# A change to a kernel

A Trainium2 kernel in Tile. Each change is traced through the code before it is run; then its result is given, and at the end why.

## The inputs

From the reference program:

~~~python
D_MODEL = 1024
BATCH = 1
SEQ = 512
DEPTH = 2
D_MIX = D_MODEL
D_SGU = D_MIX // 2
SGU_GROUPS = 4
SGU_GROUP_DIM = D_SGU // SGU_GROUPS
CHUNK = 128
D_ATTN = D_MIX - D_SGU
N_HEADS = 4
HEAD_DIM = D_ATTN // N_HEADS // 2
V_HEAD_DIM = 2 * HEAD_DIM
ROT_DIM = HEAD_DIM // 4
ROPE_THETA = 500000.0
Q_BLOCK = 128
D_FF = 2816
CONV_WIDTH = 3
EPS = 1e-6
D_IN = 2 * D_SGU + 3 * D_ATTN
kernel_name = "hybrid_sgu_diffattn_convffn"
_first_inputs = setup_inputs
_narrow_inputs = setup_inputs
~~~

The reference program's inputs, by name, type and shape:

~~~text
x: float32 [1, 512, 1024]
positions: int32 [1, 512]
attn_norm: float32 [2, 1024]
w_in: float32 [2, 1024, 2560]
sgu_v_norm: float32 [2, 512]
sgu_w_spatial: float32 [2, 4, 128, 128]
sgu_b_spatial: float32 [2, 4, 128]
lambda_q1: float32 [2, 64]
lambda_k1: float32 [2, 64]
lambda_q2: float32 [2, 64]
lambda_k2: float32 [2, 64]
subln_gain: float32 [2, 128]
w_out: float32 [2, 1024, 1024]
ffn_norm: float32 [2, 1024]
w_up: float32 [2, 1024, 5632]
conv_w: float32 [2, 3, 5632]
conv_b: float32 [2, 5632]
w_down: float32 [2, 2816, 1024]
final_norm: float32 [1024]
~~~

## The kernel

This version passes the check below. Parts that the changes do not touch are left out, as marked.

~~~python
# ... lines 1 to 5 stand in the diff
from concourse import mybir
from concourse._compat import with_exitstack
from concourse.masks import make_identity
F32 = mybir.dt.float32
F32R = mybir.dt.float32r
I32 = mybir.dt.int32
AF = mybir.ActivationFunctionType
ALU = mybir.AluOpType
PSUM = bass.MemoryType.PSUM
P = 128
S = 512
D = 1024
KD = D // P
NT = S // P
DEPTH = 2
D_SGU = 512
NG = 4
NH = 4
HD = 64
ROT = 16
HALF = ROT // 2
D_FF = 2816
NF = D_FF // P
# ... lines 29 to 34 stand in the diff
C_LN = C_FN + DEPTH * KD
C_CW = C_LN + KD
C_CB = C_CW + DEPTH * 2 * NF * 3
C_SL = C_CB + DEPTH * 2 * NF
C_VN = C_SL + DEPTH
N_PAR = C_VN + DEPTH * NG
def _pieces():
    out, rest = [], 2.0 * math.pi
    for _ in range(4):
        e = math.floor(math.log2(rest))
        q = 2.0 ** (e - 11)
        c = math.floor(rest / q) * q
        out.append(c)
        rest -= c
    return out
TWO_PI = _pieces()
MAGIC = 1.5 * 2.0**23
@with_exitstack
def trunk(ctx: ExitStack, tc, a, out):
    nc = tc.nc
# ... lines 55 to 62 stand in the diff
    ps_mm = pool("ps_mm", 4, space=PSUM)
    ps_sc = pool("ps_sc", 2, space=PSUM)
    ps_tr = pool("ps_tr", 2, space=PSUM)
    def slot(name):
        return sp.tile([P, S], F32R, tag="s", name=name)
    def fslot(name):
        return sp.tile([P, S], F32, tag="s", name=name)
    def tmp(name, n=S):
        return tp.tile([P, 514], F32, tag="t", name=name)[:, :n]
    def mm_bank(name):
        return ps_mm.tile([P, S], F32, tag="mm", name=name)
# ... lines 74 to 90 stand in the diff
        specs += [a["w_out"][l, c] for c in range(8)]
        for half in range(2):
            lo = 0 if half == 0 else FF_SPLIT[0] // 2
            hi = lo + FF_SPLIT[half] // 2
            specs += [a["w_up"][l, c] for c in range(4 * lo, 4 * hi)]
            for c in range(4):
                w = a["w_dn%d" % half][l, c]
                specs += [w[:, k * 256 : min(k + 4, FF_SPLIT[half]) * 256] for k in range(0, FF_SPLIT[half], 4)]
    loaded = []
    AHEAD = 2
    def block(i):
# ... lines 102 to 122 stand in the diff
    nxt = [0]
    def next_block():
        nxt[0] += 1
        return block(nxt[0] - 1)
    def feat_step(banks, x, w, col, first, last):
        (xh, xl), (h, lo) = x, w
        for j, b in enumerate(banks):
            c = slice(col + j * P, col + j * P + P)
            mm(b, h[:, c], xh, start=first, stop=False)
            mm(b, h[:, c], xl, start=False, stop=False)
            mm(b, lo[:, c], xh, start=False, stop=last)
    def feat_gemm(banks, xs):
        for k, x in enumerate(xs):
            if k % 4 == 0:
                w = next_block()
            feat_step(banks, x, w, k % 4 * 256, k == 0, k == len(xs) - 1)
            yield
    def tok_gemm(banks, xs):
        for k, (xh, xl) in enumerate(xs):
            if k % 4 == 0:
                h, lo = next_block()
            c = slice(k % 4 * 256, (k % 4 + 1) * 256)
            last = k == len(xs) - 1
            for t in range(NT):
                ts = slice(t * P, (t + 1) * P)
                o = banks[t // 2][:, t % 2 * 256 : t % 2 * 256 + 256]
                mm(o, xh[:, ts], h[:, c], start=k == 0 and t % 2 == 0, stop=False)
                mm(o, xh[:, ts], lo[:, c], start=False, stop=False)
                mm(o, xl[:, ts], h[:, c], start=False, stop=last and t % 2 == 1)
# ... lines 152 to 175 stand in the diff
        T = lambda n: sm.tile([P, W], F32, tag=n, name=n, bufs=1)
        r = T("rr")
        v.tensor_tensor(
            out=r.rearrange("p (t f) -> p t f", f=HALF),
            in0=posf.unsqueeze(2).to_broadcast([P, NT, HALF]),
            in1=invf.unsqueeze(1).to_broadcast([P, NT, HALF]),
            op=ALU.mult,
        )
        def turns(name, unit):
            k = T(name)
            v.tensor_scalar(k, r, 1.0 / (2.0 * math.pi) / unit, MAGIC, op0=ALU.mult, op1=ALU.add)
            v.tensor_scalar(k, k, MAGIC, unit, op0=ALU.subtract, op1=ALU.mult)
# ... lines 188 to 208 left out
        v.tensor_scalar(cs, cs, -1.0, math.pi / 2, op0=ALU.mult, op1=ALU.add)
        sn = T("sn")
        nc.scalar.activation(sn, r, AF.Sin)
        nc.scalar.activation(cs, cs, AF.Sin)
        for nm, src, dst, fill in (("c", cs, CT, 1.0), ("s", sn, ST, 0.0)):
            wide = tp.tile([P, 514], F32, tag="t", name=f"wide{nm}")[:, :S]
            nc.gpsimd.memset(wide, fill)
            w5 = wide.rearrange("p (t c x f) -> p t c x f", t=NT, c=2, f=HALF)
            s3 = src.rearrange("p (t f) -> p t f", f=HALF)
            for c in range(2):
                if nm == "c":
                    v.tensor_copy(w5[:, :, c, 0, :], s3)
# ... lines 221 to 230 stand in the diff
        t = sm.tile([P, n], F32, tag=f"rt{n}", name=f"{name}t", bufs=2)
        v = nc.vector
        v.tensor_scalar(y.bitcast(I32), x.bitcast(I32), -0.5, 1597463007.0, op0=ALU.mult, op1=ALU.add)
        v.tensor_scalar(x, x, -0.5, None, op0=ALU.mult)
        for _ in range(3):
            v.tensor_mul(t, x, y)
            v.tensor_mul(t, t, y)
            v.scalar_tensor_tensor(y, t, 1.5, y, op0=ALU.add, op1=ALU.mult)
        return y
    class Norm:
        def __init__(self, tag, gcol, keep=False):
            self.tag, self.gcol, self.keep = tag, gcol, keep
# ... lines 243 to 273 stand in the diff
                    rb[:, t * P : (t + 1) * P], self.rcol[:, t : t + 1].to_broadcast([P, P]), ident
                )
            self.rstd = lp.tile([P, S], F32, tag="rstd", name=f"rstd_{self.tag}")
# ... lines 277 to 483 stand in the diff
                o = (t % 2 * 2 + g % 2) * P
                vsl = slice(o, o + P)
# ... lines 486 to 566 stand in the diff
            banks = [mm_bank(f"wo{2 * c + j}_{l}") for j in range(2)]
            run(feat_gemm(banks, mixed))
            residual(c, banks)
        pinned[0] = False
# ... lines 571 to 622 stand in the diff
    return b.transpose(1, 0, 2).reshape(P, nk * n)
def _feat(w, c0):
    return [_block(w, c0, 256, k, 4) for k in range(0, KD, 4)]
def _cols(v):
    return v.reshape(v.shape[0] // P, P, *v.shape[1:]).swapaxes(0, 1)
def _layout(i):
    w_in, w_up, w_dn, w_out = i["w_in"], i["w_up"], i["w_down"], i["w_out"]
    o_v, o_q, o_k, o_a = 512, 1024, 1536, 2048
    win, wup, wd0, wd1, wout = [], [], [], [], []
# ... lines 632 to 642 stand in the diff
    par = np.concatenate(
        [_cols(i["attn_norm"][l]) for l in range(DEPTH)]
        + [_cols(i["ffn_norm"][l]) for l in range(DEPTH)]
        + [_cols(i["final_norm"])]
        + [_cols(np.ascontiguousarray(i["conv_w"][l].T)).reshape(P, -1) for l in range(DEPTH)]
        + [_cols(i["conv_b"][l]) for l in range(DEPTH)]
        + [i["subln_gain"].T]
        + [_cols(i["sgu_v_norm"][l]) for l in range(DEPTH)],
        axis=1,
    )
    lam = np.stack([i["lambda_q1"], i["lambda_k1"], i["lambda_q2"], i["lambda_k2"]], axis=1)
    invf = (THETA ** (-np.arange(0, ROT, 2, dtype=np.float64) / ROT)).astype(np.float32)
# ... lines 655 to 680 left out
~~~

## The check

Each version is built for the chip and then run in the instruction-level simulator with its race detector on. The run must end, and the outputs must be finite and agree with the reference within bounds. A version can fail by a data race, a semaphore race, a deadlock, NaN or inf, wrong values, a read of memory that it has not written, or a refusal by the build. The simulator fills memory that was never written with NaN and refuses most reads of bytes that still belong to an earlier tile. Tile gives a tile its slot at its first write; tiles of one tag take their slots in the order in which the code first writes them, while other ready work may be reordered; a deadlock over slots is found when the kernel is built. The race detector takes semaphore waits and drains, with what follows from them, as order. Queue order serves between TensorE's matmuls and transposes, except in the row-tile case below; on another engine it does not order a compute instruction's write after an earlier compute instruction's read, whatever the distance. It also counts as data races, when nothing orders them, two engines on one PSUM bank and 32-partition quadrant, reads included; two matmuls from different row tiles of one tiling mode into one bank and quadrant; and two Pool instructions in which different Q7 cores both read or both write the same 16 partitions, the cores being counted from each operand's start partition. A wait on an engine's compute instruction covers its earlier compute instructions. Most reads of SBUF or PSUM bytes last written under another tensor's name are refused, padding included.

## Change 1, to the kernel above

~~~diff
--- before.py
+++ after.py
@@ -1,5 +1,7 @@
 import math
+from collections import deque
 from contextlib import ExitStack
+from functools import partial
 import numpy as np
 import concourse.bass as bass
 import concourse.tile as tile
@@ -29,6 +31,8 @@
 EPS = 1e-6
 THETA = 500000.0
 FF_SPLIT = (12, 10)
+HEAD_LATE = 6
+MIX_AT = (9, 10, 12, 13)
 NEG = -1e30
 C_AN = 0
 C_FN = C_AN + DEPTH * KD
@@ -55,8 +59,8 @@
     pool = lambda name, bufs, **kw: ctx.enter_context(tc.tile_pool(name=name, bufs=bufs, **kw))
     cp = pool("cp", 1)
     wp = pool("wp", 3)
-    sp = pool("sp", 40)
-    ap_ = pool("ap", 3)
+    sp = pool("sp", 43)
+    ap_ = pool("ap", 2)
     tp = pool("tp", 12)
     sm = pool("sm", 6)
     lp = pool("lp", 1)
@@ -74,17 +78,27 @@
     def tr_bank(name):
         return ps_tr.tile([P, S], F32, tag="tr", name=name)
     pinned = [False]
-    def mm(*args, **kw):
-        i = nc.tensor.matmul(*args, **kw)
+    last = {}
+    order = mybir.DependencyInfo(mybir.DependencyClass.NoSync, mybir.DependencyReason.DATA)
+    def pin(i):
         if pinned[0]:
-            tc.keep_in_program_order(i)
-    def transpose(*args):
-        i = nc.tensor.transpose(*args)
-        if pinned[0]:
-            tc.keep_in_program_order(i)
+            i = i.ins
+            if i.engine in last:
+                tc.add_manual_dep(i, last[i.engine], order, reason="order")
+            last[i.engine] = i.name
+    class Ordered:
+        def __init__(self, engine):
+            self.engine = engine
+        def __getattr__(self, op):
+            return lambda *args, **kw: pin(getattr(self.engine, op)(*args, **kw))
+    pe, act, dve, gps = Ordered(nc.tensor), Ordered(nc.scalar), Ordered(nc.vector), Ordered(nc.gpsimd)
+    mm, transpose = pe.matmul, pe.transpose
     hT = [cp.tile([P, S], F32, tag=f"hT{m}", name=f"hT{m}") for m in range(KD)]
     par = cp.tile([P, N_PAR], F32, name="par")
-    nc.scalar.dma_start(out=par, in_=a["par"])
+    nc.scalar.dma_start(out=par[:, :C_CW], in_=a["par"][:, :C_CW])
+    warm = cp.tile([P, 1], F32, name="warm")
+    dve.memset(warm, 0.0)
+    act.activation(warm, warm, AF.Sin)
     specs = []
     for l in range(DEPTH):
         specs += [a["w_in"][l, c] for c in range(20)]
@@ -102,21 +116,24 @@
         while len(loaded) <= min(i + AHEAD, len(specs) - 1):
             j = len(loaded)
             n = specs[j].shape[-1]
-            raw = wp.tile([P, 1024], F32, tag="raw", name=f"raw{j}")[:, :n]
+            raw = wp.tile([P, 1024], F32, tag="raw", name=f"raw{j}", bufs=2)[:, :n]
             h = wp.tile([P, 1024], F32R, tag="wh", name=f"wh{j}")[:, :n]
             lo = wp.tile([P, 1024], F32R, tag="wl", name=f"wl{j}")[:, :n]
             if j < KD // 4:
                 for k in range(4):
+                    m = 4 * j + k
                     c = slice(k * 256, (k + 1) * 256)
-                    nc.sync.dma_start(out=hT[4 * j + k], in_=a["xT"][4 * j + k])
+                    nc.sync.dma_start(out=hT[m], in_=a["xT"][m])
                     nc.sync.dma_start(out=raw[:, c], in_=specs[j][:, c])
-                    norm.feed(4 * j + k)
-                    nc.scalar.copy(h[:, c], raw[:, c])
-                    nc.vector.tensor_sub(lo[:, c], raw[:, c], h.bitcast(F32)[:, c])
+                    norm.scaled(m)
+                    act.copy(h[:, c], raw[:, c])
+                    dve.tensor_sub(lo[:, c], raw[:, c], h.bitcast(F32)[:, c])
+                    norm.squared(m, m < 4)
             else:
                 nc.sync.dma_start(out=raw, in_=specs[j])
-                nc.scalar.copy(h, raw)
-                eng = nc.gpsimd if (j % 3 == 1) else nc.vector
+                act.copy(h, raw)
+                mixer = j % (len(specs) // DEPTH) < 28
+                eng = gps if mixer and j > 4 or j % 3 == 1 else dve
                 eng.tensor_sub(lo, raw, h.bitcast(F32))
             loaded.append((h, lo))
         return loaded[i]
@@ -152,24 +169,29 @@
             yield
     def run(steps, n=None):
         for i, _ in enumerate(steps):
+            if due:
+                due.popleft()()
             if i + 1 == n:
                 break
+    due = deque()
+    def nothing():
+        pass
+    def flush():
+        while due:
+            due.popleft()()
     ident = cp.tile([P, P], F32, name="ident")
     make_identity(nc, ident)
     mask = cp.tile([P, S], F32, name="mask")
-    nc.gpsimd.memset(mask, 0.0)
-    nc.gpsimd.affine_select(
+    gps.memset(mask, 0.0)
+    gps.affine_select(
         out=mask[:, S - P :], in_=mask[:, S - P :], compare_op=ALU.is_ge, fill=NEG,
         base=0, pattern=[[-1, P]], channel_multiplier=1,
     )
     CT = cp.tile([P, S], F32, name="CT")
     ST = cp.tile([P, S], F32, name="ST")
+    wides = []
     def rotary_tables():
         W = NT * HALF
-        posi = sm.tile([P, NT], I32, tag="posi", name="posi", bufs=1)
-        nc.scalar.dma_start(out=posi, in_=a["pos"])
-        invf = sm.tile([P, HALF], F32, tag="invf", name="invf", bufs=1)
-        nc.scalar.dma_start(out=invf, in_=a["invf"].partition_broadcast(P))
         posf = sm.tile([P, NT], F32, tag="posf", name="posf", bufs=1)
         v = nc.vector
         v.tensor_copy(posf, posi)
@@ -221,10 +243,13 @@
                 else:
                     v.tensor_scalar(w5[:, :, c, 0, :], s3, -1.0, None, op0=ALU.mult)
                 v.tensor_copy(w5[:, :, c, 1, :], s3)
+            wides.append((nm, wide, dst))
+    def rotary_turn():
+        for nm, wide, dst in wides:
             bank = tr_bank(f"rot{nm}")
             for t in range(NT):
                 transpose(bank[:, t * P : (t + 1) * P], wide[:, t * P : (t + 1) * P], ident)
-            v.tensor_copy(dst, bank)
+            dve.tensor_copy(dst, bank)
     SHUF = [(i + HALF if i < HALF else i - HALF if i < ROT else i) for i in range(32)]
     def rsqrt(x, n, name):
         y = sm.tile([P, n], F32, tag=f"rs{n}", name=name, bufs=4)
@@ -243,31 +268,37 @@
             self.acc = lp.tile([P, S], F32, tag="acc", name=f"acc_{tag}", bufs=1)
             self.parts = []
         def feed(self, m):
+            self.scaled(m)
+            self.squared(m)
+        def scaled(self, m):
             g = par[:, self.gcol + m : self.gcol + m + 1]
             if self.keep:
                 hg = fslot(f"hg{m}_{self.tag}")
-                nc.scalar.activation(hg, hT[m], AF.Identity, scale=g)
+                act.activation(hg, hT[m], AF.Identity, scale=g)
                 self.parts.append(hg)
             else:
                 h = slot(f"gh{m}_{self.tag}")
                 lo = slot(f"gl{m}_{self.tag}")
-                nc.scalar.activation(h, hT[m], AF.Identity, scale=g)
-                nc.vector.scalar_tensor_tensor(lo, hT[m], g, h.bitcast(F32), op0=ALU.mult, op1=ALU.subtract)
+                act.activation(h, hT[m], AF.Identity, scale=g)
+                dve.scalar_tensor_tensor(lo, hT[m], g, h.bitcast(F32), op0=ALU.mult, op1=ALU.subtract)
                 self.parts.append((h, lo))
-            if m == 0:
-                nc.scalar.activation(self.acc, hT[m], AF.Square)
+        def squared(self, m, on_pool=False):
+            sq = self.acc if m == 0 else tmp(f"sq{m}_{self.tag}")
+            if on_pool:
+                gps.tensor_mul(sq, hT[m], hT[m])
             else:
-                sq = tmp(f"sq{m}_{self.tag}")
-                nc.scalar.activation(sq, hT[m], AF.Square)
-                (nc.vector if m == KD - 1 else nc.gpsimd).tensor_add(self.acc, self.acc, sq)
-        def finish(self):
+                act.activation(sq, hT[m], AF.Square)
+            if m > 0:
+                (dve if m == KD - 1 else gps).tensor_add(self.acc, self.acc, sq)
+        def sums(self):
             bank = tr_bank(f"ss_{self.tag}")
             for t in range(NT):
                 transpose(bank[:, t * P : (t + 1) * P], self.acc[:, t * P : (t + 1) * P], ident)
             ss = sm.tile([P, NT], F32, tag="ss", name=f"ss_{self.tag}", bufs=2)
-            nc.vector.reduce_sum(ss, bank.rearrange("p (t d) -> p t d", t=NT), axis=mybir.AxisListType.X)
+            dve.reduce_sum(ss, bank.rearrange("p (t d) -> p t d", t=NT), axis=mybir.AxisListType.X)
             nc.vector.tensor_scalar(ss, ss, 1.0 / D, EPS, op0=ALU.mult, op1=ALU.add)
             self.rcol = rsqrt(ss, NT, f"rcol_{self.tag}")
+        def rows(self):
             rb = tr_bank(f"sr_{self.tag}")
             for t in range(NT):
                 transpose(
@@ -277,207 +308,131 @@
             nc.scalar.copy(self.rstd, rb)
     def split(name, src, eng=None):
         h, lo = slot(f"{name}h"), slot(f"{name}l")
-        nc.scalar.copy(h, src)
-        (eng or nc.vector).tensor_sub(lo, src, h.bitcast(F32))
+        act.copy(h, src)
+        (eng or dve).tensor_sub(lo, src, h.bitcast(F32))
         return h, lo
+    posi = sm.tile([P, NT], I32, tag="posi", name="posi", bufs=1)
+    nc.scalar.dma_start(out=posi, in_=a["pos"])
+    invf = sm.tile([P, HALF], F32, tag="invf", name="invf", bufs=1)
+    nc.scalar.dma_start(out=invf, in_=a["invf"].partition_broadcast(P))
     norm = Norm("a0", C_AN)
     block(0)
+    rotary_tables()
+    nc.sync.dma_start(out=par[:, C_CW:], in_=a["par"][:, C_CW:])
     for l in range(DEPTH):
         lam_init = 0.8 - 0.6 * float(np.exp(-0.3 * l))
         xs = norm.parts
         lamv = tmp(f"lamv{l}", 4 * HD).rearrange("p (v d) -> p v d", d=HD)
-        nc.scalar.dma_start(out=lamv, in_=a["lam"][l].rearrange("(v d) -> v d", d=HD).partition_broadcast(P))
+        nc.sync.dma_start(out=lamv, in_=a["lam"][l].rearrange("(v d) -> v d", d=HD).partition_broadcast(P))
         bsb = lp.tile([P, NG, P], F32, tag="bsb", name=f"bsb{l}")
-        nc.scalar.dma_start(out=bsb, in_=a["b_s"][l].partition_broadcast(P))
+        nc.sync.dma_start(out=bsb, in_=a["b_s"][l].partition_broadcast(P))
         wsp = tmp(f"wsp{l}").rearrange("p (g q) -> p g q", g=NG)
-        nc.scalar.dma_start(out=wsp, in_=a["w_sT"][l])
-        pinned[0] = True
-        banks_q0 = [mm_bank(f"q{j}_{l}") for j in range(2)]
-        run(feat_gemm(banks_q0, xs))
-        if l == 0:
-            rotary_tables()
-        norm.finish()
-        Cr, Sr = fslot(f"Cr{l}"), fslot(f"Sr{l}")
-        nc.vector.tensor_mul(Cr, CT, norm.rstd)
-        nc.vector.tensor_mul(Sr, ST, norm.rstd)
-        lpr = sm.tile([P, 2, HD], F32, tag="lpr", name=f"lpr{l}", bufs=1)
-        nc.vector.tensor_mul(lpr, lamv[:, 0::2, :], lamv[:, 1::2, :])
-        lsum = sm.tile([P, 2], F32, tag="lsum", name=f"lsum{l}", bufs=1)
-        nc.vector.reduce_sum(lsum, lpr, axis=mybir.AxisListType.X)
-        nc.scalar.activation(lsum, lsum, AF.Exp)
-        nlam = sm.tile([P, 1], F32, tag="nlam", name=f"nlam{l}", bufs=2)
-        nc.vector.tensor_sub(nlam, lsum[:, 1:2], lsum[:, 0:1])
-        nc.vector.tensor_scalar(nlam, nlam, -lam_init, None, op0=ALU.add)
-        sgain = sm.tile([P, 1], F32, tag="sgain", name=f"sgain{l}", bufs=2)
-        nc.vector.tensor_scalar(sgain, par[:, C_SL + l : C_SL + l + 1], 1.0 - lam_init, None, op0=ALU.mult)
-        wsm = wsp
-        nc.gpsimd.affine_select(
-            out=wsm, in_=wsp, compare_op=ALU.is_ge, fill=0.0, base=0,
-            pattern=[[0, NG], [1, P]], channel_multiplier=-1,
-        )
+        nc.sync.dma_start(out=wsp, in_=a["w_sT"][l])
+        def small():
+            lpr = sm.tile([P, 2, HD], F32, tag="lpr", name=f"lpr{l}", bufs=1)
+            dve.tensor_mul(lpr, lamv[:, 0::2, :], lamv[:, 1::2, :])
+            lsum = sm.tile([P, 2], F32, tag="lsum", name=f"lsum{l}", bufs=1)
+            dve.reduce_sum(lsum, lpr, axis=mybir.AxisListType.X)
+            act.activation(lsum, lsum, AF.Exp)
+            nlam = sm.tile([P, 1], F32, tag="nlam", name=f"nlam{l}", bufs=2)
+            dve.tensor_sub(nlam, lsum[:, 1:2], lsum[:, 0:1])
+            dve.tensor_scalar(nlam, nlam, -lam_init, None, op0=ALU.add)
+            sgain = sm.tile([P, 1], F32, tag="sgain", name=f"sgain{l}", bufs=2)
+            dve.tensor_scalar(sgain, par[:, C_SL + l : C_SL + l + 1], 1.0 - lam_init, None, op0=ALU.mult)
+            return nlam, sgain
         ws_h = lp.tile([P, NG, P], F32R, tag="wsh", name=f"wsh{l}")
         ws_l = lp.tile([P, NG, P], F32R, tag="wsl", name=f"wsl{l}")
-        nc.scalar.copy(ws_h, wsm)
-        nc.gpsimd.tensor_sub(ws_l, wsm, ws_h.bitcast(F32))
-        def rope(bank, name):
-            sh = tmp(f"{name}sh")
-            nc.vector.stream_shuffle(sh, bank, SHUF)
-            t1 = tmp(f"{name}t1")
-            nc.vector.tensor_mul(t1, bank, Cr)
-            nc.gpsimd.tensor_mul(sh, sh, Sr)
-            nc.gpsimd.tensor_add(t1, t1, sh)
-            return split(name, t1)
+        def spatial():
+            gps.affine_select(
+                out=wsp, in_=wsp, compare_op=ALU.is_ge, fill=0.0, base=0,
+                pattern=[[0, NG], [1, P]], channel_multiplier=-1,
+            )
+            act.copy(ws_h, wsp)
+            gps.tensor_sub(ws_l, wsp, ws_h.bitcast(F32))
         qs, ks = [None] * NH, [None] * NH
         va = [lp.tile([P, NH, 2, P], F32R, tag=f"va{t}", name=f"va{t}_{l}") for t in range(NT)]
         scale = HD**-0.5
-        class Unit:
-            def __init__(self, h, qt):
-                self.h, self.qt, self.n = h, qt, (qt + 1) * P
-                self.name = f"{l}_{h}_{qt}"
-                if qt == 0:
-                    Unit.o = tmp(f"o{l}_{h}")
-                    Unit.esum = sm.tile([P, 2, NT], F32, tag="esum", name=f"esum{l}_{h}")
-                    Unit.ssq = sm.tile([P, NT], F32, tag="ssq", name=f"ssq{l}_{h}")
-                self.o, self.esum, self.ssq = Unit.o, Unit.esum, Unit.ssq
-            def scores(self):
-                (qh, ql), (kh, kl) = qs[self.h], ks[self.h]
-                n, qt = self.n, self.qt
-                qsl = slice(qt * P, n)
-                bk = [ps_sc.tile([P, S], F32, tag="sc", name=f"sc{self.name}_{c}") for c in range(2)]
-                for x, y, st, en in ((qh, kh, True, False), (qh, kl, False, False), (ql, kh, False, True)):
-                    for c in range(2):
-                        rows = slice(c * HD, (c + 1) * HD)
-                        mm(bk[c][:, :n], x[rows, qsl], y[rows, :n], start=st, stop=en)
-                pm = []
-                mn = sm.tile([P, 2], F32, tag="mn", name=f"mn{self.name}")
-                for c in range(2):
-                    s = tmp(f"s{self.name}_{c}")
-                    nc.vector.tensor_tensor_reduce(
-                        out=s[:, :n], in0=bk[c][:, :n], in1=mask[:, S - n :], op0=ALU.add, op1=ALU.min,
-                        scale=-scale, scalar=3e38, accum_out=mn[:, c : c + 1],
-                    )
-                    nc.scalar.activation(
-                        s[:, :n], s[:, :n], AF.Exp, bias=mn[:, c : c + 1], scale=-1.0,
-                        accum_out=self.esum[:, c, qt : qt + 1],
-                    )
-                    pm.append(s)
-                e0, e1 = self.esum[:, 0, qt : qt + 1], self.esum[:, 1, qt : qt + 1]
-                cf = sm.tile([P, 2], F32, tag="cf", name=f"cf{self.name}")
-                nc.vector.reciprocal(cf[:, 0:1], e1)
-                nc.vector.scalar_tensor_tensor(cf[:, 1:2], e0, cf[:, 0:1], nlam, op0=ALU.mult, op1=ALU.mult)
-                nc.vector.scalar_tensor_tensor(
-                    pm[0][:, :n], pm[1][:, :n], cf[:, 1:2], pm[0][:, :n], op0=ALU.mult, op1=ALU.add
-                )
-                self.p = pm[0]
-            def turn(self):
-                n = self.n
-                bt = tr_bank(f"at{self.name}")
-                for kt in range(self.qt + 1):
-                    ksl = slice(kt * P, (kt + 1) * P)
-                    transpose(bt[:, ksl], self.p[:, ksl], ident)
-                ah, al = [ap_.tile([P, S], F32R, tag=f"aT{x}", name=f"aT{x}{self.name}") for x in "hl"]
-                nc.scalar.copy(ah[:, :n], bt[:, :n])
-                nc.vector.tensor_sub(al[:, :n], bt[:, :n], ah.bitcast(F32)[:, :n])
-                self.a = ah, al
-            def values(self):
-                ah, al = self.a
-                h, qt = self.h, self.qt
-                qsl = slice(qt * P, self.n)
-                bo = tr_bank(f"av{self.name}")
-                for kt in range(qt + 1):
-                    ksl = slice(kt * P, (kt + 1) * P)
-                    v = va[kt][:, h]
-                    mm(bo[:, : 2 * P], ah[:, ksl], v.rearrange("p x d -> p (x d)"), start=kt == 0, stop=False)
-                    mm(bo[:, :P], al[:, ksl], v[:, 0], start=False, stop=kt == qt)
-                o = self.o[:, qsl]
-                nc.scalar.copy(o, bo[:, :P])
-                nc.vector.tensor_add(o, bo[:, P : 2 * P], o)
-                sq = sm.tile([P, P], F32, tag="osq", name=f"osq{self.name}", bufs=2)
-                nc.scalar.activation(sq, o, AF.Square, accum_out=self.ssq[:, qt : qt + 1])
-                if qt == NT - 1:
-                    ssq = self.ssq
-                    r0 = sm.tile([P, NT], F32, tag="r0", name=f"r0{l}_{h}")
-                    nc.vector.reciprocal(r0, self.esum[:, 0])
-                    nc.vector.tensor_mul(ssq, ssq, r0)
-                    nc.vector.tensor_mul(ssq, ssq, r0)
-                    nc.vector.tensor_scalar(ssq, ssq, 1.0 / P, EPS, op0=ALU.mult, op1=ALU.add)
-                    r = rsqrt(ssq, NT, f"or{l}_{h}")
-                    nc.vector.tensor_mul(r, r, r0)
-                    o3 = self.o.rearrange("p (t d) -> p t d", t=NT)
-                    nc.gpsimd.tensor_tensor(
-                        out=o3, in0=o3, in1=r.unsqueeze(2).to_broadcast([P, NT, P]), op=ALU.mult
-                    )
-            def head_out(self):
-                h = self.h
-                bt = tr_bank(f"ot{l}_{h}")
-                for t in range(NT):
-                    transpose(bt[:, t * P : (t + 1) * P], self.o[:, t * P : (t + 1) * P], ident)
-                yh, yl = slot(f"yah{l}_{h}"), slot(f"yal{l}_{h}")
-                nc.scalar.activation(yh, bt, AF.Identity, scale=sgain)
-                nc.vector.scalar_tensor_tensor(yl, bt, sgain, yh.bitcast(F32), op0=ALU.mult, op1=ALU.subtract)
-                ya.append((yh, yl))
-        def pair(banks, store, at, name):
-            for j in range(2):
-                store[at + j] = rope(banks[j], f"{name}{l}_{at + j}")
-        def heads(hp):
-            banks = banks_q0
-            if hp > 0:
-                banks = [mm_bank(f"q{j + 2}_{l}") for j in range(2)]
-                yield from feat_gemm(banks, xs)
-            pair(banks, qs, 2 * hp, "q")
+        def rope(banks, store, at, name):
+            t1, sh = [None, None], [None, None]
+            def turn(j):
+                sh[j] = tmp(f"{name}{l}_{at + j}sh")
+                dve.stream_shuffle(sh[j], banks[j], SHUF)
+                t1[j] = tmp(f"{name}{l}_{at + j}t1")
+                dve.tensor_mul(t1[j], banks[j], Cr)
+                gps.tensor_mul(sh[j], sh[j], Sr)
+                gps.tensor_add(t1[j], t1[j], sh[j])
+            def part(j):
+                store[at + j] = split(f"{name}{l}_{at + j}", t1[j])
+            due.extend([partial(turn, 0), partial(turn, 1), partial(part, 0), partial(part, 1)])
+        def queries(hp):
+            banks = [mm_bank(f"q{2 * hp + j}_{l}") for j in range(2)]
+            yield from feat_gemm(banks, xs)
+            rope(banks, qs, 2 * hp, "q")
+        def keys(hp):
             banks = [mm_bank(f"k{2 * hp + j}_{l}") for j in range(2)]
             yield from feat_gemm(banks, xs)
-            pair(banks, ks, 2 * hp, "k")
+            rope(banks, ks, 2 * hp, "k")
+        def values(hp):
             banks = [mm_bank(f"va{b}_{hp}_{l}") for b in range(2)]
             yield from tok_gemm(banks, xs)
-            for t in range(NT):
+            def view(t):
                 src = banks[t // 2][:, t % 2 * 256 : t % 2 * 256 + 256].rearrange("p (h d) -> p h d", h=2)
-                dst = va[t][:, 2 * hp : 2 * hp + 2]
-                r = norm.rcol[:, t : t + 1]
-                nc.scalar.activation(dst[:, :, 0], src, AF.Identity, scale=r)
-                nc.vector.scalar_tensor_tensor(
+                return src, va[t][:, 2 * hp : 2 * hp + 2], norm.rcol[:, t : t + 1]
+            def high(t):
+                src, dst, r = view(t)
+                act.activation(dst[:, :, 0], src, AF.Identity, scale=r)
+            def low(t):
+                src, dst, r = view(t)
+                dve.scalar_tensor_tensor(
                     dst[:, :, 1], src, r, dst.bitcast(F32)[:, :, 0], op0=ALU.mult, op1=ALU.subtract
                 )
-        vg, us, ya, ysg = [], [], [], []
+            due.extend([
+                lambda: (high(0), high(1)), lambda: (low(0), low(1), high(2), high(3)), lambda: (low(2), low(3)),
+            ])
+        vg, us, ya, ys = [None] * 2, [None] * NG, [None] * NH, [None] * NG
         def gate_values(gp):
             banks = [mm_bank(f"vs{b}_{gp}_{l}") for b in range(2)]
             yield from tok_gemm(banks, xs)
             gs = sm.tile([P, 8], F32, tag="gs", name=f"gs{l}_{gp}", bufs=2)
-            vts = []
-            for b in range(2):
-                vt = tmp(f"vs{l}_{gp}_{b}")
+            vts, sqs = [None] * 2, [None] * 2
+            r = []
+            def gelu(b):
+                vts[b] = tmp(f"vs{l}_{gp}_{b}")
                 for x in range(2):
                     c = slice(x * 256, x * 256 + 256)
                     t = 2 * b + x
-                    nc.scalar.activation(vt[:, c], banks[b][:, c], AF.Gelu_apprx_tanh, scale=norm.rcol[:, t : t + 1])
-                vts.append(vt)
-            for b in range(2):
-                sq = tmp(f"vq{l}_{gp}_{b}")
-                nc.scalar.activation(sq, vts[b], AF.Square)
-                nc.vector.reduce_sum(
-                    gs[:, 4 * b : 4 * b + 4], sq.rearrange("p (x d) -> p x d", d=P), axis=mybir.AxisListType.X
-                )
-            nc.vector.tensor_scalar(gs, gs, 1.0 / P, EPS, op0=ALU.mult, op1=ALU.add)
-            r = rsqrt(gs, 8, f"gr{l}_{gp}")
-            parts = []
-            for b in range(2):
+                    act.activation(vts[b][:, c], banks[b][:, c], AF.Gelu_apprx_tanh, scale=norm.rcol[:, t : t + 1])
+            def square(b):
+                sqs[b] = tmp(f"vq{l}_{gp}_{b}")
+                act.activation(sqs[b], vts[b], AF.Square)
+            def sums():
+                for b in range(2):
+                    dve.reduce_sum(
+                        gs[:, 4 * b : 4 * b + 4], sqs[b].rearrange("p (x d) -> p x d", d=P), axis=mybir.AxisListType.X
+                    )
+                nc.vector.tensor_scalar(gs, gs, 1.0 / P, EPS, op0=ALU.mult, op1=ALU.add)
+                r.append(rsqrt(gs, 8, f"gr{l}_{gp}"))
+            def normed(b):
                 v3 = vts[b].rearrange("p (x d) -> p x d", d=P)
-                nc.gpsimd.tensor_tensor(
-                    out=v3, in0=v3, in1=r[:, 4 * b : 4 * b + 4].unsqueeze(2).to_broadcast([P, 4, P]), op=ALU.mult
-                )
-                parts.append(split(f"vg{l}_{gp}_{b}", vts[b]))
-            vg.append(parts)
+                rb = r[0][:, 4 * b : 4 * b + 4].unsqueeze(2).to_broadcast([P, 4, P])
+                dve.tensor_tensor(out=v3, in0=v3, in1=rb, op=ALU.mult)
+            def parts():
+                vg[gp] = [split(f"vg{l}_{gp}_{b}", vts[b]) for b in range(2)]
+            due.extend([
+                partial(gelu, 0), partial(gelu, 1), lambda: (square(0), square(1)), sums, nothing, nothing,
+                lambda: (normed(0), normed(1)), parts,
+            ])
         def gates(c):
             banks = [mm_bank(f"u{2 * c + j}_{l}") for j in range(2)]
             yield from feat_gemm(banks, xs)
-            for j in range(2):
-                u = fslot(f"u{2 * c + j}_{l}")
-                nc.vector.tensor_mul(u, banks[j], norm.rstd)
-                us.append(u)
-            for u in us[-2:]:
-                nc.scalar.activation(u, u, AF.Gelu_apprx_tanh)
+            def one(j):
+                us[2 * c + j] = fslot(f"u{2 * c + j}_{l}")
+                dve.tensor_mul(us[2 * c + j], banks[j], norm.rstd)
+            due.extend([partial(one, 0), partial(one, 1)])
+        def gelu(g):
+            act.activation(us[g], us[g], AF.Gelu_apprx_tanh)
         def mix(g):
-            bm = tr_bank(f"mx{l}_{g}")
+            bm = mm_bank(f"mx{l}_{g}")
             for t in range(NT):
                 osl = bm[:, t * P : (t + 1) * P]
                 vh, vl = vg[g // 2][t // 2]
@@ -486,81 +441,234 @@
                 mm(osl, vh[:, vsl], ws_h[:, g, :], start=True, stop=False)
                 mm(osl, vh[:, vsl], ws_l[:, g, :], start=False, stop=False)
                 mm(osl, vl[:, vsl], ws_h[:, g, :], start=False, stop=True)
-            y = tmp(f"y{l}_{g}")
-            gain = par[:, C_VN + l * NG + g : C_VN + l * NG + g + 1]
-            nc.vector.scalar_tensor_tensor(
-                y.rearrange("p (c q) -> p c q", c=NT),
-                bm.rearrange("p (c q) -> p c q", c=NT),
-                gain,
-                bsb[:, g, :].unsqueeze(1).to_broadcast([P, NT, P]),
-                op0=ALU.mult, op1=ALU.add,
-            )
-            ysg.append(y)
+            def biased():
+                ys[g] = fslot(f"y{l}_{g}")
+                dve.scalar_tensor_tensor(
+                    ys[g].rearrange("p (c q) -> p c q", c=NT),
+                    bm.rearrange("p (c q) -> p c q", c=NT),
+                    par[:, C_VN + l * NG + g : C_VN + l * NG + g + 1],
+                    bsb[:, g, :].unsqueeze(1).to_broadcast([P, NT, P]),
+                    op0=ALU.mult, op1=ALU.add,
+                )
+            return biased
         def gated(g):
-            nc.gpsimd.tensor_mul(ysg[g], ysg[g], us[g])
-            ysg[g] = split(f"ys{l}_{g}", ysg[g])
-        def rest():
+            dve.tensor_mul(ys[g], ys[g], us[g])
+            ys[g] = split(f"ys{l}_{g}", ys[g])
+        class Head:
+            def __init__(self, h):
+                self.o = tmp(f"o{l}_{h}")
+                self.esum = sm.tile([P, 2, NT], F32, tag="esum", name=f"esum{l}_{h}")
+                self.ssq = sm.tile([P, NT], F32, tag="ssq", name=f"ssq{l}_{h}")
+        class Unit:
+            def __init__(self, h, qt, head):
+                self.h, self.qt, self.n, self.head = h, qt, (qt + 1) * P, head
+                self.name = f"{l}_{h}_{qt}"
+            def scores(self):
+                (qh, ql), (kh, kl) = qs[self.h], ks[self.h]
+                n = self.n
+                qsl = slice(n - P, n)
+                bk = [ps_sc.tile([P, S], F32, tag="sc", name=f"sc{self.name}_{c}") for c in range(2)]
+                for x, y, st, en in ((qh, kh, True, False), (qh, kl, False, False), (ql, kh, False, True)):
+                    for c in range(2):
+                        rows = slice(c * HD, (c + 1) * HD)
+                        mm(bk[c][:, :n], x[rows, qsl], y[rows, :n], start=st, stop=en)
+                self.mn = sm.tile([P, 2], F32, tag="mn", name=f"mn{self.name}")
+                self.p = [tmp(f"s{self.name}_{c}") for c in range(2)]
+                for c in range(2):
+                    dve.tensor_tensor_reduce(
+                        out=self.p[c][:, :n], in0=bk[c][:, :n], in1=mask[:, S - n :], op0=ALU.add, op1=ALU.min,
+                        scale=-scale, scalar=3e38, accum_out=self.mn[:, c : c + 1],
+                    )
+            def exps(self):
+                n, qt = self.n, self.qt
+                for c in range(2):
+                    p = self.p[c][:, :n]
+                    act.activation(
+                        p, p, AF.Exp, bias=self.mn[:, c : c + 1], scale=-1.0,
+                        accum_out=self.head.esum[:, c, qt : qt + 1],
+                    )
+            def difference(self):
+                n, qt = self.n, self.qt
+                e0, e1 = [self.head.esum[:, c, qt : qt + 1] for c in range(2)]
+                p0, p1 = [self.p[c][:, :n] for c in range(2)]
+                cf = sm.tile([P, 2], F32, tag="cf", name=f"cf{self.name}")
+                nc.vector.reciprocal(cf[:, 0:1], e1)
+                nc.vector.scalar_tensor_tensor(cf[:, 1:2], e0, cf[:, 0:1], nlam, op0=ALU.mult, op1=ALU.mult)
+                dve.scalar_tensor_tensor(p0, p1, cf[:, 1:2], p0, op0=ALU.mult, op1=ALU.add)
+            def turn(self):
+                self.bt = tr_bank(f"at{self.name}")
+                for kt in range(self.qt + 1):
+                    ksl = slice(kt * P, (kt + 1) * P)
+                    transpose(self.bt[:, ksl], self.p[0][:, ksl], ident)
+            def high(self):
+                n = self.n
+                self.a = [ap_.tile([P, S], F32R, tag=f"aT{x}", name=f"aT{x}{self.name}") for x in "hl"]
+                act.copy(self.a[0][:, :n], self.bt[:, :n])
+            def low(self):
+                n = self.n
+                ah, al = self.a
+                dve.tensor_sub(al[:, :n], self.bt[:, :n], ah.bitcast(F32)[:, :n])
+            def values(self):
+                ah, al = self.a
+                qt = self.qt
+                self.bo = tr_bank(f"av{self.name}")
+                for kt in range(qt + 1):
+                    ksl = slice(kt * P, (kt + 1) * P)
+                    v = va[kt][:, self.h]
+                    mm(self.bo[:, : 2 * P], ah[:, ksl], v.rearrange("p x d -> p (x d)"), start=kt == 0, stop=False)
+                    mm(self.bo[:, :P], al[:, ksl], v[:, 0], start=False, stop=kt == qt)
+                self.o = self.head.o[:, qt * P : (qt + 1) * P]
+            def out(self):
+                dve.reduce_sum(self.o, self.bo[:, : 2 * P].rearrange("p (x d) -> p d x", x=2), axis=mybir.AxisListType.X)
+            def out_square(self):
+                sq = sm.tile([P, P], F32, tag="osq", name=f"osq{self.name}", bufs=2)
+                act.activation(sq, self.o, AF.Square, accum_out=self.head.ssq[:, self.qt : self.qt + 1])
+            def out_rms(self):
+                v, ssq = nc.vector, self.head.ssq
+                r0 = sm.tile([P, NT], F32, tag="r0", name=f"r0{self.name}")
+                v.reciprocal(r0, self.head.esum[:, 0])
+                v.tensor_mul(ssq, ssq, r0)
+                v.tensor_mul(ssq, ssq, r0)
+                v.tensor_scalar(ssq, ssq, 1.0 / P, EPS, op0=ALU.mult, op1=ALU.add)
+                self.r = rsqrt(ssq, NT, f"or{self.name}")
+                v.tensor_mul(self.r, self.r, r0)
+            def out_norm(self):
+                o3 = self.head.o.rearrange("p (t d) -> p t d", t=NT)
+                dve.tensor_tensor(out=o3, in0=o3, in1=self.r.unsqueeze(2).to_broadcast([P, NT, P]), op=ALU.mult)
+            def out_turn(self):
+                self.bt = (mm_bank if self.h < 2 else tr_bank)(f"ot{self.name}")
+                for t in range(NT):
+                    transpose(self.bt[:, t * P : (t + 1) * P], self.head.o[:, t * P : (t + 1) * P], ident)
+            def out_high(self):
+                yh, yl = ya[self.h] = slot(f"yah{self.name}"), slot(f"yal{self.name}")
+                act.activation(yh, self.bt, AF.Identity, scale=sgain)
+            def out_low(self):
+                yh, yl = ya[self.h]
+                dve.scalar_tensor_tensor(yl, self.bt, sgain, yh.bitcast(F32), op0=ALU.mult, op1=ALU.subtract)
+        def products():
             yield from gate_values(0)
+            yield from queries(0)
             yield from gate_values(1)
+            yield from keys(0)
+            yield from values(0)
+            yield from queries(1)
+            yield from keys(1)
+            yield from values(1)
             yield from gates(0)
             yield from gates(1)
-        before = None
-        late = []
-        run(heads(0))
-        for hp in range(2):
-            fill = heads(1) if hp == 0 else filler
-            if hp == 0:
-                filler = rest()
-            for h in (2 * hp, 2 * hp + 1):
-                for qt in range(NT):
-                    unit = Unit(h, qt)
-                    unit.scores()
-                    run(fill, 1)
-                    if before:
-                        before.turn()
-                    if late:
-                        late.pop().head_out()
-                    run(fill, 2)
-                    if before:
-                        before.values()
-                        if before.qt == NT - 1:
-                            late.append(before)
-                    before = unit
-            if hp == 0:
-                run(fill)
-        run(filler, 1)
-        before.turn()
-        run(filler, 2)
-        before.values()
-        mix(0)
-        run(filler, 2)
-        mix(1)
-        gated(0)
+            yield from project()
+        pairs = []
+        def project():
+            pairs.extend([mm_bank(f"wo{2 * c + j}_{l}") for j in range(2)] for c in range(2))
+            for k0 in range(0, KD, 2):
+                w = next_block()
+                for c in range(2):
+                    for k in (k0, k0 + 1):
+                        x = [ya[0], ya[1], ya[2], ys[0], ys[1], ys[2], ys[3], ya[3]][k]
+                        feat_step(pairs[c], x, w, (2 * c + k - k0) * 256, k == 0, k == KD - 1)
+                        yield
+        pinned[0] = True
+        last.clear()
+        steps = products()
+        run(steps, 8)
+        due.extend([nothing, nothing])
+        run(steps, 2)
+        norm.sums()
+        run(steps, 3)
+        norm.rows()
+        run(steps, 2)
+        if l == 0:
+            rotary_turn()
+        Cr, Sr = fslot(f"Cr{l}"), fslot(f"Sr{l}")
+        dve.tensor_mul(Cr, CT, norm.rstd)
+        dve.tensor_mul(Sr, ST, norm.rstd)
+        run(steps, 13)
+        spatial()
+        run(steps, 12)
+        nlam, sgain = small()
+        todo = [(h, qt) for h in range(NH) for qt in range(NT)]
+        units = []
+        biased = []
+        def at(i):
+            return units[i] if 0 <= i < len(units) else None
+        for i in range(len(todo) + 2):
+            u0 = None
+            u1, u2, u3 = at(i - 1), at(i - 2), at(i - 3)
+            ot = at(i - HEAD_LATE)
+            if ot and ot.qt < NT - 1:
+                ot = None
+            if ot:
+                ot.out_turn()
+                ot.out_high()
+            if u3:
+                u3.out()
+            if biased:
+                biased.pop()()
+            if i < len(todo):
+                h, qt = todo[i]
+                if qt == 0:
+                    head = Head(h)
+                units.append(Unit(h, qt, head))
+                u0 = units[i]
+                u0.scores()
+            if ot:
+                ot.out_low()
+            run(steps, 1)
+            if u1:
+                u1.turn()
+            if u0:
+                u0.exps()
+            elif i == len(todo):
+                gelu(0)
+                gelu(1)
+            if u3:
+                u3.out_square()
+                if u3.qt == NT - 1:
+                    u3.out_rms()
+            run(steps, 1)
+            if u1:
+                u1.high()
+            if u0:
+                u0.difference()
+            if u1:
+                u1.low()
+            n3 = at(i - 4)
+            if n3 and n3.qt == NT - 1:
+                n3.out_norm()
+            if u2:
+                u2.values()
+            if i in MIX_AT:
+                biased.append(mix(MIX_AT.index(i)))
+            if i < 8:
+                run(steps, 1)
+            if i == len(todo):
+                gated(0)
+                gelu(2)
+                gelu(3)
+        end = units[-1]
+        end.out()
+        run(steps, 1)
         gated(1)
-        run(filler, 2)
-        before.head_out()
-        run(filler)
-        mix(2)
-        mix(3)
+        end.out_square()
+        end.out_rms()
+        run(steps, 2)
         gated(2)
+        run(steps, 2)
+        end.out_norm()
         gated(3)
-        mixed = ya + ysg
+        run(steps, 1)
+        end.out_turn()
+        end.out_high()
+        end.out_low()
+        run(steps)
+        flush()
+        mixed = [ya[0], ya[1], ya[2], ys[0], ys[1], ys[2], ys[3], ya[3]]
         norm = Norm(f"f{l}", C_FN + l * KD)
         def residual(c, banks):
             for j in range(2):
                 m = 2 * c + j
-                nc.vector.tensor_add(hT[m], banks[j], hT[m])
+                dve.tensor_add(hT[m], banks[j], hT[m])
                 norm.feed(m)
-        pairs = [[mm_bank(f"wo{2 * c + j}_{l}") for j in range(2)] for c in range(2)]
-        for c in range(2):
-            w = next_block()
-            for k in range(4):
-                feat_step(pairs[c], mixed[k], w, k * 256, k == 0, False)
-        for k0 in (4, 6):
-            w = next_block()
-            for c in range(2):
-                for k in (k0, k0 + 1):
-                    feat_step(pairs[c], mixed[k], w, (2 * c + k - k0) * 256, False, k == 7)
         for c in range(2):
             residual(c, pairs[c])
         for c in range(2, 4):
@@ -571,52 +679,59 @@
         xs = norm.parts
         def conv(bank, f, name):
             u = tmp(f"up_{name}", S + 2)
-            nc.gpsimd.memset(u[:, 0:2], 0.0)
-            nc.vector.tensor_mul(u[:, 2:], bank, norm.rstd)
+            gps.memset(u[:, 0:2], 0.0)
+            dve.tensor_mul(u[:, 2:], bank, norm.rstd)
             w = lambda j: par[:, C_CW + (l * 2 * NF + f) * 3 + j :][:, 0:1]
             b = par[:, C_CB + l * 2 * NF + f :][:, 0:1]
             c = tmp(name)
-            nc.scalar.activation(c, u[:, 0:S], AF.Identity, scale=w(0), bias=b)
+            act.activation(c, u[:, 0:S], AF.Identity, scale=w(0), bias=b)
             for j in (1, 2):
-                nc.vector.scalar_tensor_tensor(c, u[:, j : j + S], w(j), c, op0=ALU.mult, op1=ALU.add)
+                dve.scalar_tensor_tensor(c, u[:, j : j + S], w(j), c, op0=ALU.mult, op1=ALU.add)
             return c
         f0 = 0
         last_layer = l == DEPTH - 1
         for half in range(2):
             nf = FF_SPLIT[half]
-            act = []
+            acts = []
             for pr in range(nf // 2):
                 f = f0 + 2 * pr
                 gb = [mm_bank(f"g{f + j}_{l}") for j in range(2)]
-                run(feat_gemm(gb, xs))
+                steps = feat_gemm(gb, xs)
+                vb = [mm_bank(f"v{f + j}_{l}") for j in range(2)]
+                more = feat_gemm(vb, xs)
                 if half == 0 and pr == 0:
-                    norm.finish()
+                    run(steps, 6)
+                    norm.sums()
+                    run(steps)
+                    run(more, 1)
+                    norm.rows()
+                run(steps)
                 gs = []
                 for j in range(2):
                     c = conv(gb[j], f + j, f"cg{l}_{f + j}")
-                    nc.scalar.activation(c, c, AF.Silu)
+                    act.activation(c, c, AF.Silu)
                     gs.append(c)
-                vb = [mm_bank(f"v{f + j}_{l}") for j in range(2)]
-                run(feat_gemm(vb, xs))
+                run(more)
                 for j in range(2):
                     c = conv(vb[j], NF + f + j, f"cv{l}_{f + j}")
-                    nc.vector.tensor_mul(c, c, gs[j])
-                    act.append(split(f"ac{l}_{f + j}", c, nc.gpsimd))
+                    dve.tensor_mul(c, c, gs[j])
+                    acts.append(split(f"ac{l}_{f + j}", c, gps))
             f0 += nf
             if half == 1:
                 norm = Norm(f"a{l + 1}", C_LN if last_layer else C_AN + (l + 1) * KD, keep=last_layer)
             for c in range(4):
                 banks = [mm_bank(f"dn{half}_{2 * c + j}_{l}") for j in range(2)]
-                run(feat_gemm(banks, act))
+                run(feat_gemm(banks, acts))
                 for j in range(2):
                     m = 2 * c + j
-                    nc.vector.tensor_add(hT[m], banks[j], hT[m])
+                    dve.tensor_add(hT[m], banks[j], hT[m])
                     if half == 1:
                         norm.feed(m)
-    norm.finish()
+    norm.sums()
+    norm.rows()
     for m in range(KD):
         y = norm.parts[m]
-        (nc.gpsimd if m % 3 == 2 else nc.vector).tensor_mul(y, y, norm.rstd)
+        (gps if m % 3 == 2 else nc.vector).tensor_mul(y, y, norm.rstd)
         nc.sync.dma_start(out=out[m], in_=y)
 def _block(w, c0, n, k0, nk):
     b = w[k0 * P : (k0 + nk) * P, c0 : c0 + n].reshape(nk, P, n)
@@ -632,11 +747,11 @@
     n0, n1 = FF_SPLIT
     for l in range(DEPTH):
         w = w_in[l]
-        win.append([b for c in (o_q, o_k, o_a, o_q + 256, o_k + 256, o_a + 256, o_v, o_v + 256, 0, 256) for b in _feat(w, c)])
-        wo = np.concatenate([w_out[l][D_SGU:], w_out[l][:D_SGU]])
+        win.append([b for c in (o_v, o_q, o_v + 256, o_k, o_a, o_q + 256, o_k + 256, o_a + 256, 0, 256) for b in _feat(w, c)])
+        wo = w_out[l].reshape(KD, P, D)[[4, 5, 6, 0, 1, 2, 3, 7]].reshape(D, D)
         part = lambda c, k, n: _block(wo, 256 * c, 256, k, n)
         both = lambda k: np.concatenate([part(0, k, 2), part(1, k, 2)], axis=1)
-        wout.append([part(0, 0, 4), part(1, 0, 4), both(4), both(6)] + [b for c in (2, 3) for b in _feat(wo, 256 * c)])
+        wout.append([both(k) for k in (0, 2, 4, 6)] + [b for c in (2, 3) for b in _feat(wo, 256 * c)])
         wup.append([b for c in range(NF // 2) for o in (0, D_FF) for b in _feat(w_up[l], o + 256 * c)])
         wd0.append([_block(w_dn[l], 256 * c, 256, 0, n0) for c in range(4)])
         wd1.append([_block(w_dn[l], 256 * c, 256, n0, n1) for c in range(4)])
~~~

### Trace

**Step 1. The hunks in order.**
- Imports, and the constants `HEAD_LATE = 6` and `MIX_AT = (9, 10, 12, 13)`.
- Pools: `sp` 40→43, `ap_` 3→2.
- `pin` and `Ordered`: NoSync order edges for each engine. The `par` load is split at `C_CW`. A `warm` tile is added.
- `block`: tag `raw` gets `bufs=2`, `feed` splits into `scaled` and `squared`, and more `lo` subtractions go to GpSimd.
- `run` pops one `due` item per step.
- `posi` and `invf` load earlier. The rotary transposes move to `rotary_turn`, and both `wide` tiles (tag `t`) are held until then.
- `Norm.finish` splits into `sums` and `rows`.
- Mixer: a single generator, `products`, and a staged unit loop. `bm` and two `ot` banks move to `ps_mm`, `ys` moves to tag `s`, and `out` becomes one `reduce_sum`.
- FFN: `vb` is declared early.
- Layout: `win`, `wo` and `wout` are reordered.

**Step 2. SBUF growth.** `sp` adds 3×2048 = 6144 bytes. `ap_` has two tags and drops 2×2048. `raw` drops 4096. `warm` adds one padded tile. The net change is about −2 KiB, so space is not in question.

**Step 3. Step numbering.** Each gemm yields 8 times.

| Gemm | Steps |
|---|---|
| vs0 | 1–8 |
| q0 | 9–16 |
| vs1 | 17–24 |
| k0 | 25–32 |
| va0 | 33–40 |
| q1 | 41–48 |
| k1 | 49–56 |
| va1 | 57–64 |
| u0 | 65–72 |
| u1 | 73–80 |
| project | 81–96 |

A gemm's tail extends `due` at the start of the next gemm's first step. The prologue runs 8+2+3+2+13+12 = 40 steps. Trips 0–7 run three steps each (41–64), and trips 8–17 run two each (65–84). The epilogue runs 85, 86–87, 88–89, 90, then the rest. `win` lists `o_v, o_q, o_v+256, o_k, o_a, o_q+256, o_k+256, o_a+256, 0, 256`, which matches the table.

**Step 4. Are names defined before deferred reads?**
- Two `nothing` items pop at 9 and 10. `norm.sums()` follows step 10, and `gelu(0)`, which needs `rcol`, pops at 11.
- The eight vs0 items take 11–18. The q0 rope takes 19–22, and `Cr` is written after step 15.
- vs1's items take 25–32. k0's rope takes 33–36, so `ks[0]` exists for trip 0.
- va0's items pop at 41, 42 and 43. The first `values` is in trip 2.
- q1's rope takes 49–52 and k1's takes 57–60. Head 2 first scores in trip 8, after step 64.
- va1's items pop at 65, 66 and 67. Unit 8's `values` is in trip 10, after step 70.
- `us[0:2]` are written at 73–74 and `us[2:4]` at 81–82. Trip 16 runs 81, then `gelu(0)` and `gelu(1)`, then 82, then `gelu(2)` and `gelu(3)`.

Every reader follows its writer.

**Step 5. Does `project` read `x` too early?**
- Steps 81–84 use k = 0, 1. `ya[0]` and `ya[1]` come from units 3 and 7, in trips 9 and 13.
- Step 85 uses `ya[2]`, from unit 11 in trip 17.
- Step 86 uses `ys[0]`, split in trip 16.
- Step 89 uses `ys[1]`, gated after 85.
- Step 90 uses `ys[2]`, gated after 87.
- Step 93 uses `ys[3]` and step 94 uses `ya[3]`, both set before the final `run`.

The `wo` row order `[4,5,6,0,1,2,3,7]` pairs attention heads 0–2, the four gates and head 3 in the order of `mixed`. The column `(2c+k−k0)*256` matches `both(k)`.

**Step 6. Do the four `ps_mm` slots suffice under pinned order?** One gemm holds two banks while the previous pair drains.
- vs0's banks are freed at 11–12, and vs1 needs them at 17.
- q0's banks are freed at 19–20. Later pairs drain within about three steps.
- From step 68, u0 holds two banks and va1's are free.
- Trip 9 writes `ot` (head 0) first, after step 66. At that moment u0 holds 2 slots and va1 holds 2.
- `low(0)` and `low(1)` popped at 66, so va1's bank 0 has no later reader and `ot` takes it. The releasing VectorE reads precede `ot` in program order.
- `mix(0)` at the end of trip 9 finds va1's bank 1 freed at 67.
- In trip 10, `biased` frees `bm0` and `mix(1)` takes a slot. Trip 11 frees it.
- Trip 12 runs 73–74. u1 takes the two free slots, `one(0)` and `one(1)` free u0's, and `mix(2)` takes one.
- In trip 13, `ot` (head 1) is the fourth: u1 ×2, `bm2` and `ot`. `biased` and `out_low` release two before `mix(3)`.
- Steps 81–82 take two slots for `pairs[0]` while u1 drains, and step 83 takes the other two. Heads 2 and 3 use `tr_bank`.

The peak is four on every trip.

**Step 7. The two `ps_tr` slots.** In trip i, `bo` of unit i−3 is freed by `u3.out()`. `turn` then takes a bank, which `low` frees, and `values` takes a bank. `units[11]` is the `ot` at i = 17, when `bo` of unit 14 plus `ot` make two, and both are read before the next allocation. At i = 17 `u1 = at(16)` is None. `units[15]` (head 3) takes its bank after `end.out()`. For `ap_` with 2 bufs, `u1.high` writes unit i−1 while unit i−2 awaits `values`, and unit i−3 is finished. Two slots are exactly enough.

**Step 8. Tag `t`, 12 slots.**
- At step 13 of layer 0: 2 `wide`, `lamv`, `wsp`, 2 `vts` and 2 `sqs` make 8.
- Steps 25–28 hold the same set without `wide`.
- In the loop: up to two `o` tiles (head 0's lives until trip 9, when head 1's is live), at most 4 score tiles, and 4 rope tiles in trips 2–6, when two `o` at most are live. The peak is about 10.

This stays below 12.

**Step 9. Tag `s`, 43 slots.** `xs` (16) lives until step 80.
- By step 60: `vg` 8, `qs` 8, `ks` 8, and `Cr`/`Sr` 2 make 42. Head 0's q and k finish scoring in trip 3 (−4). At steps 51–52: 16+8+2+8+4 = 38, less 4. At 59–60 the count is 34+4 = 38.
- After step 58 `Cr` and `Sr` are dead, and after trip 7 head 1 is dead, leaving 16+8+8 = 32.
- Trip 9 adds `ya0` (34). Trips 10–11 add `ys0` and `ys1` (36). After trip 11 head 2 is dead (−4), and `vg[0]` died after `mix(1)` (−4).
- Later additions are 2 `us`, 2 `ya` and 2 `ys`.

The count never nears 43.

**Step 10. Weight ring.** With `AHEAD = 2`, block i+2 is written while i and i+1 are live, which fills the three `wh`/`wl` slots. Block i−1's matmuls precede that write in program order. `raw` with 2 slots waits on the copy and subtraction of an earlier block, which are earlier in program order.

**Step 11. Direction of `pin`.** The call `add_manual_dep(i, last[...], ...)` passes the new instruction and the earlier one's name, so edges point back in program order. `last.clear()` restarts the chain for each layer. Instructions left on `nc.vector` are free to move. In the FFN, `run(more, 1)` holds four banks before `rows`, which uses `ps_tr`, so no cycle forms.

**Step 12. New operands.**
- `out` reads one PSUM input as `p d x` and reduces x, giving high plus low columns as before. All 256 columns are written by the first `start` matmul.
- `gps.tensor_mul(sq, hT, hT)` is SBUF only, with all operands starting at partition 0, so each core keeps its own 16 partitions.
- `par[:, C_CW:]` is loaded before the `C_SL`, `C_VN` and conv reads.
- `warm` is memset before its read.
- In `ps_mm`, `high` and `low` touch one bank from two engines. The Trainium skill's page "PSUM — Partial Sum Buffer" calls that a collision when unordered. `low(t)` reads `dst`, written by `high(t)`, and both highs of a bank precede its lows. A wait on `high(0)` alone would not cover `high(1)`, so that pair rests on Tile's serialization of same-bank accesses, the pattern the earlier loop also relied on.

**Step 13. Weighing.** No fault is certain. The tightest point is trip 9's `ot` bank in `ps_mm`, which is closed by `low(0), low(1)` popping at step 66, before `ot.out_turn()`. The residual risk is a slot deadlock from the pinned orders. The version should pass.

Verdict before the run: it passes the check (chance of passing: 77 in 100).

### Result

The version passed the check.

## Why change 1 passed

A near version deadlocked:

~~~text
DeadlockException: Deadlock detected!
Tile bsb1_4995 (needed by I-4996, InstDMACopy from kernel.py::328) is waiting for a slot of tag 'bsb' of pool 'lp' (bufs=1); all of that tag's slots are held by bsb0_260.
Tile raw21_1873 (needed by I-1876, InstDMACopy from kernel.py::133) is waiting for a slot of tag 'raw' of pool 'wp' (bufs=2); all of that tag's slots are held by raw19_1618, raw20_1740.
Tile ot0_0_3_1527 (needed by I-1528, InstMatmult from kernel.py::93) is waiting for a slot of tag 'mm' of pool 'ps_mm' (bufs=4); all of that tag's slots are held by mx0_0_1514, u0_0_1464, u1_0_1465, va1_1_0_1214.
[cut]
~~~

From that version to this one:

~~~diff
--- before.py
+++ after.py
@@ -33,5 +33,5 @@
 FF_SPLIT = (12, 10)
 HEAD_LATE = 6
-MIX_AT = (8, 9, 13, 14)
+MIX_AT = (9, 10, 12, 13)
 NEG = -1e30
 C_AN = 0
@@ -698,8 +698,11 @@
                 gb = [mm_bank(f"g{f + j}_{l}") for j in range(2)]
                 steps = feat_gemm(gb, xs)
+                vb = [mm_bank(f"v{f + j}_{l}") for j in range(2)]
+                more = feat_gemm(vb, xs)
                 if half == 0 and pr == 0:
                     run(steps, 6)
                     norm.sums()
                     run(steps)
+                    run(more, 1)
                     norm.rows()
                 run(steps)
@@ -709,6 +712,5 @@
                     act.activation(c, c, AF.Silu)
                     gs.append(c)
-                vb = [mm_bank(f"v{f + j}_{l}") for j in range(2)]
-                run(feat_gemm(vb, xs))
+                run(more)
                 for j in range(2):
                     c = conv(vb[j], NF + f + j, f"cv{l}_{f + j}")
~~~

The tightest place is tag `mm` of `ps_mm`, four slots, which now also holds `bm = mm_bank(...)` and the `ot` banks of heads 0 and 1, with TensorE and the `dve` calls each pinned in program order. The rule comes from the code: a bank's first write needs a slot whose readers do not stand behind that write.

At the top of trip 9, after step 66, u0 holds two banks. `low(2), low(3)`, the last readers of va1's second bank, pop only at step 67, after `ot.out_low()` in the `dve` chain. va1's first bank was freed at step 66, so three slots are held and `ot.out_turn()` takes the fourth. `MIX_AT = (9, 10, 12, 13)` keeps that slot free, because `mix(0)` comes at the end of trip 9.

The near version had `MIX_AT = (8, 9, 13, 14)`, so `mix(0)` took that slot in trip 8. The message shows `ot0_0_3_1527` waiting on `mx0_0_1514, u0_0_1464, u1_0_1465, va1_1_0_1214`. `bm` is released only by `biased.pop()()`, which the `dve` chain orders behind `u3.out()`. That call reads a `bo` whose matmuls come before `ot`, so the message does not name the closing edge. The code supplies it: `biased` first writes `ys[0]` of tag `s`, and tiles of one tag are first written in code order, so that write comes after `yh` of the same tag, which `ot.out_high()` writes from the waiting `ot` bank. The stuck `raw21_1873` is a consequence, since the `act.copy` of `raw19`, issued at step 69, stands behind `ot.out_high()`.

The trace in hindsight. Step 6 decided it: "va1's bank 0 has no later reader and `ot` takes it". It did not state that this holds because `mix(0)` comes after `ot`.

False steps:
- Step 6, "The peak is four on every trip": in trip 11 `bm1` is freed at the top, and only u0's two banks remain through steps 71–72.
- Step 6, "At that moment u0 holds 2 slots and va1 holds 2": va1 holds one, because `low(0)` and `low(1)` freed its first bank at step 66, as the next bullet says.
- Step 9, "The count never nears 43": in the first half of the FFN, `xs` holds 16 slots and the twelve `ac` splits hold 24, which makes 40.
- Step 9, "At 59–60 the count is 34+4 = 38": `Cr` and `Sr` are dead after step 58, as its next line says, so the count is 36.
- Step 9, "Later additions are 2 `us`, 2 `ya` and 2 `ys`": this leaves out `us[2:4]`, `ya[2]`, `ya[3]` and the split pairs of `ys`. It does no harm, since the 16 slots of `xs` are free after step 80.

The result settles the doubt about a slot deadlock for this build. Step 11's edge direction and step 12's same-bank ordering rested on builder behaviour that is not printed. The chip was not run.

To carry over. When a change moves short-lived tiles into a PSUM tag shared with the gemms and pins engine order, list the slot holders at each first write, trip by trip. A constant that moves one such allocation by a trip can fill the last slot.
